# A change to a kernel

A Trainium2 kernel in raw Bass for eight cores. Each change is traced through the code before it is run; then its result is given, and at the end why.

## The reference

~~~python
import jax, jax.numpy as jnp
from jax import lax
import numpy as np
D_MODEL = 2048
BATCH = 8
SEQ = 2048
DEPTH = 1
CHUNK = 64
SUB_CHUNK = 16
N_SUB = CHUNK // SUB_CHUNK
A_HEADS = 8
A_HEAD_DIM = 128
A_WIDTH = A_HEADS * A_HEAD_DIM
B_HEADS = 4
B_KEY_DIM = 128
B_VAL_DIM = 256
B_KEY_WIDTH = B_HEADS * B_KEY_DIM
B_VAL_WIDTH = B_HEADS * B_VAL_DIM
GK_RANK = 16
GATE_LOGIT_NORMALIZER = 16.0
IN_WIDTH = 4 * A_WIDTH + 2 * B_KEY_WIDTH + 2 * B_VAL_WIDTH + GK_RANK + 2 * D_MODEL
FFN_HIDDEN = -(-(8 * D_MODEL) // (3 * 256)) * 256
N_MOD = 6
EPS = 1e-6
kernel_name = "hgrn2_gla_parallel_hybrid_adaln"
def _in_split_points():
    sizes = [A_WIDTH] * 4 + [B_KEY_WIDTH] * 2 + [B_VAL_WIDTH] * 2 + [GK_RANK, D_MODEL, D_MODEL]
    return [int(v) for v in np.cumsum(sizes)[:-1]]
def rmsnorm(x, w):
    x32 = x.astype(jnp.float32)
    y = x32 * lax.rsqrt(jnp.mean(x32 * x32, axis=-1, keepdims=True) + EPS)
    return (y * w.astype(jnp.float32)).astype(x.dtype)
def to_heads(t, n_heads):
    b, s, hd = t.shape
    return t.reshape(b, s, n_heads, hd // n_heads).transpose(0, 2, 1, 3)
def gated_head_rmsnorm(o, gate, w):
    b, h, t, dv = o.shape
    y = o * lax.rsqrt(jnp.mean(o * o, axis=-1, keepdims=True) + EPS) * w.astype(jnp.float32)
    y = y.transpose(0, 2, 1, 3).reshape(b, t, h * dv)
    return (y * jax.nn.silu(gate.astype(jnp.float32))).astype(gate.dtype)
def chunked_gated_linear_recurrence(q, k, v, g):
    out_dtype = v.dtype
    q, k, v, g = (t.astype(jnp.float32) for t in (q, k, v, g))
    bsz, nh, seq, dk = q.shape
    dv = v.shape[-1]
    nc = seq // CHUNK
    def to_chunks(t):
        return t.reshape(bsz, nh, nc, CHUNK, t.shape[-1]).transpose(2, 0, 1, 3, 4)
    sub_idx = jnp.arange(CHUNK) // SUB_CHUNK
    mask_off = sub_idx[None, :] < jnp.arange(N_SUB)[:, None]
    mask_diag = jnp.tril(jnp.ones((SUB_CHUNK, SUB_CHUNK), dtype=bool))
    eye_sub = jnp.eye(N_SUB, dtype=jnp.float32)
    def step(state, inp):
        qc, kc, vc, gc = inp
        b = jnp.cumsum(gc, axis=2)
        o_inter = jnp.einsum('bhid,bhde->bhie', qc * jnp.exp(b), state)
        bs = b.reshape(bsz, nh, N_SUB, SUB_CHUNK, dk)
        qs = qc.reshape(bsz, nh, N_SUB, SUB_CHUNK, dk)
        ks = kc.reshape(bsz, nh, N_SUB, SUB_CHUNK, dk)
        ref = jnp.concatenate([jnp.zeros_like(bs[:, :, :1, -1]), bs[:, :, :-1, -1]], axis=2)
        q_off = qs * jnp.exp(bs - ref[:, :, :, None, :])
        expo_off = jnp.where(mask_off[None, None, :, :, None],
                             ref[:, :, :, None, :] - b[:, :, None, :, :], -jnp.inf)
        k_off = kc[:, :, None] * jnp.exp(expo_off)
        a_off = jnp.einsum('bhsid,bhsjd->bhsij', q_off, k_off)
        expo_d = jnp.where(mask_diag[None, None, None, :, :, None],
                           bs[:, :, :, :, None, :] - bs[:, :, :, None, :, :], -jnp.inf)
        a_diag = jnp.sum(qs[:, :, :, :, None, :] * ks[:, :, :, None, :, :] * jnp.exp(expo_d), axis=-1)
        a_diag = jnp.einsum('bhsij,sr->bhsirj', a_diag, eye_sub).reshape(bsz, nh, N_SUB, SUB_CHUNK, CHUNK)
        attn = a_off + a_diag
        o_intra = jnp.einsum('bhsij,bhje->bhsie', attn, vc).reshape(bsz, nh, CHUNK, dv)
        b_last = b[:, :, -1]
        k_dec = kc * jnp.exp(b_last[:, :, None, :] - b)
        new_state = jnp.exp(b_last)[..., None] * state + jnp.einsum('bhjd,bhje->bhde', k_dec, vc)
        return new_state, o_inter + o_intra
    state0 = jnp.zeros((bsz, nh, dk, dv), jnp.float32)
    _, o = lax.scan(step, state0, (to_chunks(q), to_chunks(k), to_chunks(v), to_chunks(g)))
    o = o.transpose(1, 2, 0, 3, 4).reshape(bsz, nh, seq, dv)
    return o.astype(out_dtype) if out_dtype != jnp.float32 else o
def hybrid_mixer(h, lower_bound, w_in, w_gk2, b_gk2, a_norm_w, b_norm_w, w_up_a, w_up_b, w_o):
    proj = h @ w_in
    (qa, fa, ia, ga, qb, kb, vb, gb, gk_low, ma, mb) = jnp.split(proj, _in_split_points(), axis=-1)
    f = lower_bound + (1.0 - lower_bound) * jax.nn.sigmoid(fa.astype(jnp.float32))
    o_a = chunked_gated_linear_recurrence(
        to_heads(jax.nn.silu(qa), A_HEADS), to_heads(1.0 - f, A_HEADS),
        to_heads(ia, A_HEADS), to_heads(jnp.log(f), A_HEADS))
    y_a = gated_head_rmsnorm(o_a.astype(jnp.float32), ga, a_norm_w)
    gk = jax.nn.log_sigmoid((gk_low @ w_gk2 + b_gk2).astype(jnp.float32)) / GATE_LOGIT_NORMALIZER
    o_b = chunked_gated_linear_recurrence(
        to_heads(qb, B_HEADS) * (B_KEY_DIM ** -0.5), to_heads(kb, B_HEADS),
        to_heads(vb, B_HEADS), to_heads(gk, B_HEADS))
    y_b = gated_head_rmsnorm(o_b.astype(jnp.float32), gb, b_norm_w)
    merged = jax.nn.sigmoid(ma) * (y_a @ w_up_a) + jax.nn.sigmoid(mb) * (y_b @ w_up_b)
    return merged @ w_o
def swiglu(h, w_ffn_in, w_ffn_out):
    gate, up = jnp.split(h @ w_ffn_in, 2, axis=-1)
    return (jax.nn.silu(gate) * up) @ w_ffn_out
def setup_inputs(seed: int = 0) -> dict:
    key = jax.random.key(seed)
    ks = jax.random.split(key, 20)
    D, L = D_MODEL, DEPTH
    def nrm(k, shape, s):
        return jax.random.normal(k, shape, jnp.float32) * s
    return {
        "x": nrm(ks[0], (BATCH, SEQ, D), 1.0),
        "c": nrm(ks[1], (BATCH, D), 1.0),
        "w_ada": nrm(ks[2], (L, D, N_MOD * D), 0.5 * D ** -0.5),
        "b_ada": nrm(ks[3], (L, N_MOD * D), 0.01),
        "norm1_w": 1.0 + nrm(ks[4], (L, D), 0.02),
        "w_in": nrm(ks[5], (L, D, IN_WIDTH), D ** -0.5),
        "w_gk2": nrm(ks[6], (L, GK_RANK, B_KEY_WIDTH), GK_RANK ** -0.5),
        "b_gk2": nrm(ks[7], (L, B_KEY_WIDTH), 0.01),
        "lb_param": nrm(ks[8], (L + 1, A_WIDTH), 0.5),
        "a_norm_w": 1.0 + nrm(ks[9], (L, A_HEAD_DIM), 0.02),
        "b_norm_w": 1.0 + nrm(ks[10], (L, B_VAL_DIM), 0.02),
        "w_up_a": nrm(ks[11], (L, A_WIDTH, D), A_WIDTH ** -0.5),
        "w_up_b": nrm(ks[12], (L, B_VAL_WIDTH, D), B_VAL_WIDTH ** -0.5),
        "w_o": nrm(ks[13], (L, D, D), D ** -0.5),
        "norm2_w": 1.0 + nrm(ks[14], (L, D), 0.02),
        "w_ffn_in": nrm(ks[15], (L, D, 2 * FFN_HIDDEN), D ** -0.5),
        "w_ffn_out": nrm(ks[16], (L, FFN_HIDDEN, D), FFN_HIDDEN ** -0.5),
        "final_norm_w": 1.0 + nrm(ks[17], (D,), 0.02),
    }
def reference(x, c, w_ada, b_ada, norm1_w, w_in, w_gk2, b_gk2, lb_param, a_norm_w, b_norm_w,
              w_up_a, w_up_b, w_o, norm2_w, w_ffn_in, w_ffn_out, final_norm_w):
    lb_all = jnp.cumsum(jax.nn.softmax(lb_param.astype(jnp.float32), axis=0), axis=0)
    cond = jax.nn.silu(c)
    for l in range(DEPTH):
        mod = (cond @ w_ada[l] + b_ada[l])[:, None, :]
        sh1, sc1, gt1, sh2, sc2, gt2 = jnp.split(mod, N_MOD, axis=-1)
        h = rmsnorm(x, norm1_w[l]) * (1.0 + sc1) + sh1
        x = x + gt1 * hybrid_mixer(h, lb_all[l], w_in[l], w_gk2[l], b_gk2[l], a_norm_w[l], b_norm_w[l],
                                   w_up_a[l], w_up_b[l], w_o[l])
        h = rmsnorm(x, norm2_w[l]) * (1.0 + sc2) + sh2
        x = x + gt2 * swiglu(h, w_ffn_in[l], w_ffn_out[l])
    return rmsnorm(x, final_norm_w)
~~~

## The kernel

This version passes the check below. Parts that the changes do not touch are left out, as marked.

~~~python
import numpy as np
import concourse.bass as bass
import concourse.mybir as mybir
from concourse.bass_utils import run_bass_kernel_spmd
from contextlib import ExitStack
F32 = mybir.dt.float32
BF16 = mybir.dt.bfloat16
AF = mybir.ActivationFunctionType
ALU = mybir.AluOpType
D = 2048
T = 2048
ST = 1024
NST = T // ST
EPS = 1e-6
UNIT = 512
KB = 1024
NSLOT = 6
GK = 4
SM_BADA = 0
SM_N1 = 96
SM_N2 = 112
SM_NF = 128
SM_LB0 = 144
SM_LB1 = 152
SM_ANW = 160
SM_BNW = 161
SM_BGK = 163
SM_C = 167
SM_LO = 183
NSM = 184
KA = 10
TABLE = {AF.Tanh: 'S', AF.Silu: 'S', AF.Ln: 'L', AF.Exp: 'L'}
# ... lines 33 to 51 left out
    def cols(self, lo, hi, p0=None, parts=None):
        return Tl(self.base, self.name, self.off + lo * self.esz, hi - lo, self.dtype,
                  self.parts if parts is None else parts, self.p0 if p0 is None else p0, self.fixed, self.gran)
class Key:
    def __init__(self, ap, keys):
        self.ap, self.keys = ap, keys
# ... lines 58 to 60 left out
LAT = {'pe': 0.21, 'act': 0.12, 'dve': 0.10, 'pool': 0.15}
class Graph:
    def __init__(self, nc, es):
        self.nc, self.es = nc, es
        self.eng = {'pe': nc.tensor, 'act': nc.scalar, 'dve': nc.vector, 'pool': nc.gpsimd, 'sp': nc.sync}
        self.ops = []
        self.lastw = {}
        self.readers = {}
        self.K = 0.0
        self.nsem = 0
    def newsem(self, name):
        self.nsem += 1
        return self.es.enter_context(self.nc.semaphore(f"{name}_{self.nsem}"))
# ... lines 74 to 107 left out
    def schedule(self):
# ... lines 109 to 126 left out
        while left:
# ... lines 128 to 136 left out
            for o in cand[e]:
                if o.ready <= bt + 1e-9:
                    k = o.key
                    if e == 'act' and o.table is not None and o.table != table:
                        k += 7.0
                    if pk is None or k < pk:
# ... lines 143 to 145 left out
            cost = o.cost
            if e == 'act' and o.table is not None and o.table != table:
                cost += 1.3
                table = o.table
# ... lines 150 to 161 left out
            for s in o.succs:
                so = ops[s]
                so.npred -= 1
                r = o.end + (0.03 if (so.eng == e and e == 'pe') else lat)
                if so.eng == e and o.dsem is None and so.preds[o.idx] == 1:
                    r = o.end
                if so.preds[o.idx] == 0:
# ... lines 169 to 175 left out
    def emit(self):
# ... lines 177 to 181 left out
        for o in self.order:
# ... lines 183 to 185 left out
            for p, kind in o.preds.items():
                po = self.ops[p]
                if kind == 0 or (po.dsem is None and po.eng == e):
                    if kind == 0 or e == 'pe':
                        continue
# ... lines 191 to 215 left out
def build_nc(trace=None):
    nc = bass.Bass("TRN2", target_bir_lowering=False)
    def din(name, shape):
        return nc.dram_tensor(name, list(shape), F32, kind="ExternalInput").ap()
# ... lines 220 to 230 left out
    w_upb_d = din("w_upb_l", [16, 128, 1024])
    w_o_d = din("w_o_l", [16, 128, 2048])
    w_fi_d = din("w_fi_l", [88, 128, 2048])
    xn_d = din("x_next", [ST // 128, 128, D])
    scr_d = nc.dram_tensor("scr", [128, 2048], F32).ap()
    hn_d = nc.dram_tensor("h_next", [16, 128, ST], BF16).ap()
    w_fo_d = din("w_fo_l", [16, 128, 5632])
    outT = nc.dram_tensor("outT", [16, 128, T], F32, kind="ExternalOutput").ap()
    with ExitStack() as es:
        g = Graph(nc, es)
        SBb = es.enter_context(nc.sbuf_tensor("SB", [128, 207 * KB // 4], F32))
        PSb = [es.enter_context(nc.psum_tensor(f"PS{i}", [128, 512], F32)) for i in range(8)]
        def sb(off, n, dt, parts=128):
            return Tl(SBb, 'SB', off, n, dt, parts)
        def bank(i, dt=F32):
            return Tl(PSb[i], 'PS', 0, 512 if dt == F32 else 1024, dt, keys=(('PS', i),))
        o = 0
        def const(n, dt, gran=0):
            nonlocal o
            t = Tl(SBb, 'SB', o, n, dt, gran=gran)
            if gran:
                t = Tl(SBb, 'SB', o, n, dt, keys=None, gran=gran)
            o += (n * t.esz + 63) // 64 * 64
            return t
# ... lines 255 to 269 left out
        a2 = const(16, F32, gran=4)
        gt1h = const(16, F32, gran=4)
        bsc1 = const(16, F32, gran=4)
        alpha = const(8, F32, gran=4)
# ... lines 274 to 279 left out
        WOF = 16 * KB
        HT = 44 * KB
        MG = 76 * KB
        Y = 108 * KB
        Z = 140 * KB
        def ring(off, n, cols, dt):
            esz = 2 if dt == BF16 else 4
            tiles = [sb(off + i * cols * esz, cols, dt) for i in range(n)]
            st = [0]
            def nxt():
                st[0] += 1
                return tiles[(st[0] - 1) % n]
            return nxt
# ... lines 293 to 324 left out
        def dbank():
            dpos[0] += 1
            return dring[(dpos[0] - 1) % len(dring)]
        def sbank():
            spos[0] += 1
            return 4 + (spos[0] - 1) % 4
        wsem = [g.newsem("w") for _ in range(NSLOT)]
        wpos = [0]
        def isap(x):
            return isinstance(x, Tl)
        def act(out, in_, func, bias=None, scale=None, key=0.0):
            kw = {}
            if bias is not None:
                kw['bias'] = bias.ap if isap(bias) else bias
            if scale is not None:
                kw['scale'] = scale.ap if isap(scale) else scale
            aps = [x for x in (bias, scale) if isap(x)]
            n = in_.ncols
            cost = 0.19 + n * 0.000833 + 0.09 * len(aps)
            return g.op('act', lambda e: e.activation(out=out.ap, in_=in_.ap, func=func, **kw), reads=[in_] + aps,
                 writes=[out], cost=cost, key=key, table=TABLE.get(func))
        def tt(out, in0, in1, op, key=0.0, in1ap=None, outap=None, in0ap=None):
            return g.op('dve', lambda e: e.tensor_tensor(out=outap if outap is not None else out.ap,
                                                  in0=in0ap if in0ap is not None else in0.ap,
                                                  in1=in1ap if in1ap is not None else in1.ap, op=op),
                 reads=[in0, in1], writes=[out], cost=0.155 + in0.ncols * 0.00104, key=key)
        def hsum(out, in0, in1, op, key=0.0):
            g.op('dve', lambda e: e.tensor_tensor(out=out.ap, in0=in0.ap, in1=in1.ap, op=op),
                 reads=[in0, in1], writes=[out], cost=0.155 + in0.ncols * 0.00053, key=key)
        def ts(out, in0, s1, s2, op0, op1, key=0.0):
            aps = [x for x in (s1, s2) if isap(x)]
            v1 = s1.ap if isap(s1) else s1
            v2 = s2.ap if isap(s2) else s2
            g.op('dve', lambda e: e.tensor_scalar(out=out.ap, in0=in0.ap, scalar1=v1, scalar2=v2, op0=op0, op1=op1),
                 reads=[in0] + aps, writes=[out], cost=0.16 + in0.ncols * 0.00052 + 0.05 * len(aps), key=key)
        def stt(out, in0, s, in1, op0, op1, key=0.0, accum=None):
            aps = [s] if isap(s) else []
            v = s.ap if isap(s) else s
            kw = {'accum_out': accum.ap} if accum is not None else {}
            return g.op('dve', lambda e: e.scalar_tensor_tensor(out=out.ap, in0=in0.ap, scalar=v, in1=in1.ap, op0=op0, op1=op1, **kw),
                 reads=[in0, in1] + aps, writes=[out] + ([accum] if accum is not None else []),
                 cost=0.2 + in0.ncols * 0.00104 + (0.1 if accum is not None else 0), key=key)
        def copy(out, in_, key=0.0, eng='dve', outap=None, inap=None, n=None):
            n = in_.ncols if n is None else n
            if eng == 'dve':
                f = 0.00052 if in_.name == 'SB' else 0.00104
                g.op('dve', lambda e: e.tensor_copy(out=outap if outap is not None else out.ap,
                                                    in_=inap if inap is not None else in_.ap),
                     reads=[in_], writes=[out], cost=0.155 + n * f, key=key)
            else:
                act(out, in_, AF.Copy, key=key)
        def dma(q, out, in_, sem, reads=(), writes=(), nbytes=0, key=0.0, after=(), behind=()):
            oa = out.ap if hasattr(out, 'keys') else out
            ia = in_.ap if hasattr(in_, 'keys') else in_
            return g.op(q, lambda e: e.dma_start(out=oa, in_=ia), reads=list(reads), writes=list(writes), dsem=sem,
                        nbytes=nbytes, cost=0.6, key=key, after=after, behind=behind)
        def memset(t, v):
            g.op('dve', lambda e: e.memset(t.ap, v), writes=[t], cost=0.1 + t.ncols * 0.001)
        def mm(fns, reads, writes, cost, key=0.0):
            g.op('pe', fns, reads=reads, writes=writes, cost=cost, key=key)
        hold = []
        def wload(src, ncols, key=0.0, after=()):
            i = wpos[0] % NSLOT
            wpos[0] += 1
            t = sb(WOF + i * 4096, ncols, BF16)
            full = sb(WOF + i * 4096, 2048, BF16)
            dma('pool', t, src, wsem[i], writes=[full], nbytes=128 * ncols * 4, key=key - 20.0, after=list(after) + hold)
            return t
        def H(t, hf):
            if isinstance(t, tuple):
                return t[hf[0] // 512].cols(hf[0] % 512, hf[0] % 512 + hf[1]) if isinstance(hf, tuple) else t[hf]
            if isinstance(hf, tuple):
                return t.cols(hf[0], hf[0] + hf[1])
            return t.cols(hf * 512, hf * 512 + 512)
        def width(hf):
            return hf[1] if isinstance(hf, tuple) else 512
        def dense_half(w, acts, hf, evac, gk=GK):
            nk = len(acts)
            n = width(hf)
            p = bank(dbank()).cols(0, n)
            for k0 in range(0, nk, gk):
                ks = range(k0, min(nk, k0 + gk))
                fns = [(lambda e, k=k: e.matmul(p.ap, w.ap[:, k * 128:(k + 1) * 128], H(acts[k], hf).ap,
                                                start=(k == 0), stop=(k == nk - 1))) for k in ks]
                mm(fns, [w] + [H(acts[k], hf) for k in ks], [p], 0.000421 * n * len(ks))
                g.K += 0.000421 * n * len(ks)
            evac(hf, p)
        def dense(src, acts, evac, gk=GK):
            w = wload(src, len(acts) * 128)
            for hf in range(2):
                dense_half(w, acts, hf, evac, gk)
        wpairs, spairs, upos = [0], [0], [0]
        s_t, s_pos = [sb((32 + 2 * i) * KB, 1024, BF16) for i in range(4)], [0]
        def r_s():
            s_pos[0] += 1
            return s_t[(s_pos[0] - 1) % 4]
        r_so = ring(34 * KB, 4, 768, BF16)
        def ck(t, k, n=1):
            return t.cols(512 * k, 512 * (k + n))
        def cks(t, n):
            return [ck(t, k) for k in range(n)]
        def two(ts, k):
            st = (ts[k + 1].off - ts[k].off) // 2
            return sb(ts[k].off, 2 * st, BF16).ap.rearrange("p (n t) -> p n t", t=st)[:, :, 0:512]
        def bsums(b11, b12, b21, b22, o1, o2, o3, o4, ks, key=0.0):
            for o_, a, b in ((o1, b12, b11), (o2, b22, o1), (o4, b21, o2), (o3, b22, b12)):
                for k in ks:
                    g.op('dve', lambda e, o_=two(o_, k), a=two(a, k), b=two(b, k): e.tensor_tensor(out=o_, in0=a, in1=b, op=ALU.subtract),
                         reads=a[k:k + 2] + b[k:k + 2], writes=o_[k:k + 2], cost=0.7, key=key)
        def quarters(ts):
            n = len(ts) // 2
            return [[H(t, hf) for t in ts[n * i:n * i + n]] for i in range(2) for hf in range(2)]
        def product(p, w, t, n, first):
            for k0 in range(0, n, GK):
                m = min(GK, n - k0)
                fns = [(lambda e, k=k: e.matmul(p.ap, w.ap[:, k * 128:(k + 1) * 128], t[k].ap,
                                                start=(first and k == 0), stop=(k == n - 1), skip_group_check=True))
                       for k in range(k0, k0 + m)]
                mm(fns, [w.cols(k0 * 128, (k0 + m) * 128)] + t[k0:k0 + m] + ([] if first and k0 == 0 else [p]), [p],
                   0.2154 * m)
                g.K += 0.2154 * m
        def seven(srcs, n, bs, evs):
            r = wpairs[0] % 2
            w1_, w2_ = [], []
            for i, src in enumerate(srcs):
                if n == 4:
                    j = upos[0] % 4
# ... lines 452 to 471 left out
            for p, w, t, first, ev in ((x, a11, b11, True, evs[0]), (y, a12, b21, True, evs[1]), (z, s1, t1, True, evs[2]),
# ... lines 473 to 475 left out
                ev(p)
        def add_pair(f0, f1, srcs, n, bs, gate, last):
            sc = [gate(f) for f in (f0, f1)]
            xx = [[H(xres[f], hf) for hf in range(2)] for f in (f0, f1)]
            def dv(i, hf):
                def ev(p):
                    x = xx[i][hf]
                    return stt(x, p, sc[i], x, ALU.mult, ALU.add)
                return ev
            def fin(i, hf):
                def ev(p):
                    o_ = dv(i, hf)(p)
                    last(i, hf, o_)
                return ev
            seven(srcs, n, bs, (dv(0, 0), fin(0, 0), dv(1, 1), dv(0, 1), fin(0, 1), fin(1, 1), fin(1, 0)))
# ... lines 491 to 520 left out
        def sm(c0, n=1):
            return smalls.cols(c0, c0 + n)
# ... lines 523 to 528 left out
        ts(bsc1, sm(SM_BADA + 16, 16), 1.0, None, ALU.add, ALU.bypass)
        def col(t, i):
            return t.cols(i, i + 1)
        def ada_chunk(m, w, key):
            stt(w, w, 1.0, cond, ALU.mult, ALU.mult, accum=col(modr, m), key=key)
        def norm_finish(acc, rs, hf):
            accs = acc if isinstance(acc, list) else [acc]
            p = bank(sbank()).cols(0, width(hf))
            mm([lambda e, n=n, a=a: e.matmul(p.ap, onesD.ap, H(a, hf).ap, start=(n == 0), stop=(n == len(accs) - 1))
                for n, a in enumerate(accs)], [onesD] + [H(a, hf) for a in accs], [p], 0.0018 * width(hf) * len(accs))
            act(H(rs, hf), p, AF.Ln, bias=EPS)
            act(H(rs, hf), H(rs, hf), AF.Exp, scale=-0.5)
        parts = {'g0': sb(202 * KB, 1024, F32), 'f1': sb(Z + 24 * KB, 1024, F32), 'q1': sb(194 * KB, 1024, F32),
                 'g1': sb(198 * KB, 1024, F32), 'g4': sb(MG + 24 * KB, 1024, F32), 'g5': sb(MG + 28 * KB, 1024, F32),
                 'g2': sb(Z + 10 * KB, 1024, F32), 'g3': sb(Z + 14 * KB, 1024, F32),
                 'v0': sb(Y, 4096, F32), 'v1': sb(Y + 16 * KB, 4096, F32)}
        early = ('f1', 'q1', 'g1', 'g2', 'g3', 'g4', 'g5')
        wcol = {'f': 8, 'q': 0, 'g': 24}
        firsts = ('f0', 'q0', 'g0')
        startw = {}
        made = set()
        ccol = sb(206 * KB + 512, 16, BF16)
        def phaseA_first():
# ... lines 552 to 574 left out
            gate = {1: 8, 2: 11}
            banks = {n_: [bank(2 * j + hf) for hf in range(2)] for j, n_ in enumerate(firsts)}
            KB_ = 16 - KA
            mods = [(kc, i) for kc in range(16) for i in range(2)]
# ... lines 579 to 591 left out
            for n_ in firsts:
                wq.append((n_, 1, w_in_d[wcol[n_[0]]][:, KA * 128:], t))
            wpre = {3: 'f0', 5: 'q0', 7: 'g0'}
            wo, vo = [0], [0]
            order = []
# ... lines 597 to 614 left out
            wi = 0
            for n, (kc, i) in enumerate(mods):
                while wi < len(wq) and n >= nphase1 - 2 and td + 3.3 + wq[wi][2].shape[-1] * 512e-6 / 0.31 + 3.0 > wq[wi][3]:
                    seq.append(('w',) + wq[wi][:3])
                    td += wq[wi][2].shape[-1] * 512e-6 / 0.31
# ... lines 620 to 626 left out
            for x_ in seq:
                if x_[0] == 'w':
                    startload(*x_[1:])
                else:
# ... lines 631 to 637 left out
                    if i == 1:
                        for hf in range(2):
                            act(H(hT[kc], hf), H(xall[kc], hf), AF.Identity, bias=col(mod, kc), scale=col(a1, kc), key=-350)
                    if n == nphase1 - 1:
                        chunks(range(KA), 0, banks)
# ... lines 643 to 652 left out
        def modulate(kc, i, w):
# ... lines 654 to 659 left out
            else:
                p = col(modr, m)
                ada_chunk(m, w, -400 - g.K)
            if i == 0:
                ts(col(a1, kc), p, col(bsc1, kc), sm(SM_N1 + kc), ALU.add, ALU.mult, key=-400 - g.K)
            else:
                tt(col(mod, m), p, sm(SM_BADA + m), ALU.add, key=-400 - g.K)
        def chunks(kcs, kk, banks):
            for kc in kcs:
                for n_ in firsts:
                    w = startw[n_, kk][0][0]
                    for hf in range(2):
                        p = banks[n_][hf]
                        mm([lambda e, p=p, w=w, hf=hf, kc=kc, n_=n_: e.matmul(
                            p.ap, w.ap[:, (kc - kcs[0]) * 128:(kc - kcs[0] + 1) * 128], H(hT[kc], hf).ap,
                            start=(kc == 0 or n_ == 'g0' and kc == KA), stop=(kc == 15 or n_ == 'g0' and kc == KA - 1))], [w, H(hT[kc], hf)] + ([p] if kc else []), [p], 0.2154, key=-100 - g.K)
        def done_w():
            if dring[0] != 6:
                return
            for n_ in early:
                if (n_, 0) in startw and n_ not in made:
                    made.add(n_)
                    for hf in range(2):
                        dense_half(startw[n_, 0][0][0], hT[0:KA], hf, lambda hf, p, n_=n_: copy(H(parts[n_], hf), p, eng='act'))
            for n_ in ('v0', 'v1'):
                l_ = startw.get((n_, 2), [])
                if n_ not in made and len(l_) == (KA + 3) // 4:
                    made.add(n_)
                    vgroup(int(n_[1]), parts[n_], l_)
# ... lines 689 to 696 left out
        def stats_next(k):
            for i in (2 * k, 2 * k + 1):
                x = n_s()
                dma('sp', x, xn_d[i // 4, :, (i % 4) * 512:(i % 4) * 512 + 512], psem[i % 2], writes=[x], nbytes=1 << 18)
                acc_ = sqN.cols(8 * (i % 4) + i // 4, 8 * (i % 4) + i // 4 + 1)
                g.op('act', lambda e, x=x, acc_=acc_: e.activation(out=x.ap, in_=x.ap, func=AF.Square, accum_out=acc_.ap),
                     reads=[x], writes=[x, acc_], cost=0.75, key=8)
# ... lines 704 to 717 left out
        def apply_next(i):
            k, c0 = i % 16, i // 16 * 256
            x, o_ = n_x(), n_o()
            dma('sp', x, xT[k, :, ST + c0:ST + c0 + 256], psem[2 + i % 3], writes=[x], nbytes=1 << 17)
            tt(x, x, bank(6 + c0 // 512).cols(c0 % 512, c0 % 512 + 256), ALU.mult, key=8)
            act(o_, x, AF.Identity, bias=col(mod, k), scale=col(a1, k), key=8)
            dma('sp', hn_d[k, :, c0:c0 + 256], o_, osN[i % 2], reads=[o_], writes=[Key(None, (('DR', k),))], nbytes=1 << 16, key=8)
        def fetch_next():
            for i in range(4):
                dst = hT[4 * i].cols(0, 4096)
                dma('sp', dst.ap.rearrange("p (k t) -> p k t", k=4), hn_d[4 * i:4 * i + 4].rearrange("k p t -> p k t"),
                    xsem[i], reads=[Key(None, (('DR', k),)) for k in range(4 * i, 4 * i + 4)], writes=[dst], nbytes=1 << 20, key=-8)
        class Hd:
            pass
        def rr(t, c):
            return t.ap.rearrange("p (n t) -> p n t", t=c)
        def scan(dst, src, mask):
            g.op('dve', lambda e: e.tensor_tensor_scan(out=dst.ap, data0=mask.ap, data1=src.ap, initial=0.0,
                                                       op0=ALU.mult, op1=ALU.add),
                 reads=[mask, src], writes=[dst], cost=1.22)
        def kdec(h, hf, eb, C):
            n = 512 // C
            b0, b1 = H(h.B0, hf), H(h.B1, hf)
            tt(b1, b0, eb, ALU.mult, outap=rr(b1, C), in0ap=rr(b0, C),
               in1ap=rr(eb, C)[:, :, C - 1:C].broadcast_to([128, n, C]))
            e_ = h.ebl.cols(hf * n, hf * n + n)
            copy(e_, eb, outap=e_.ap.rearrange("p (n o) -> p n o", o=1), inap=rr(eb, C)[:, :, C - 1:C], n=n)
        hcount = [0]
        def newhead(ne):
            h = Hd()
            h.B0, h.B1, h.B2, h.B5 = r_B0(), r_B1(), r_B2(), r_B5()
            h.B4 = [r_B4() for _ in range(ne)]
            h.ebl = ebl_t[hcount[0] % 3]
            h.n = hcount[0]
            hcount[0] += 1
            return h
# ... lines 754 to 778 left out
        def frontA(i, h, pre={}):
            ebs = {}
            def ev_f(hf, p):
                th, b, eb, enb = r_th(), r_b(), r_eb(), r_enb()
                act(th, p, AF.Tanh, scale=0.5)
                act(b, th, AF.Ln, bias=col(alpha, i), scale=col(beta, i))
                scan(b, b, cm64)
                act(eb, b, AF.Exp)
                act(enb, b, AF.Exp, scale=-1.0)
                stt(H(h.B0, hf), th, 1.0, enb, ALU.subtract, ALU.mult)
                kdec(h, hf, eb, 64)
                ebs[hf] = eb
            def ev_q(hf, p):
                q = r_sq()
                act(q, p, AF.Silu)
                stt(H(h.B2, hf), q, col(nbeta, i), ebs[hf], ALU.mult, ALU.mult)
            def ev_g(hf, p):
                act(H(h.B4[0], hf), p, AF.Silu)
# ... lines 797 to 823 left out
        def frontB(i, h):
            ebs, enbs = {}, {}
            for hf in range(2):
                p = bank(dbank())
                mm([lambda e, p=p, hf=hf, w_=w_, n_=n_: e.matmul(p.ap, w_.ap[:, i * 128:(i + 1) * 128], gkl[hf].ap,
                                                                 start=(n_ == 0), stop=(n_ == 1))
                    for n_, w_ in enumerate((wg_hi, wg_lo))], [wg_hi, wg_lo, gkl[hf]], [p], 0.43)
                b, eb, enb = r_b(), r_eb(), r_enb()
                act(b, p, AF.Exp, bias=col(nbgk, i), scale=-1.0)
                act(b, b, AF.Ln, bias=1.0)
                scan(b, b, cm128)
# ... lines 835 to 837 left out
            def ev_k(hf, p):
                tt(H(h.B0, hf), p, enbs[hf], ALU.mult)
                kdec(h, hf, ebs[hf], 128)
            def ev_q(hf, p):
                stt(H(h.B2, hf), p, 128.0 ** -0.5, ebs[hf], ALU.mult, ALU.mult)
# ... lines 843 to 847 left out
        def tail(h, C, dv, vt, vcol, pers, nw, ychunks):
# ... lines 849 to 854 left out
            def stile(c):
                return r_S[(scount[0] + c // gs) % 3].cols((c % gs) * dv, (c % gs) * dv + dv)
            def sbf(c):
                return r_Sbf[(scount[1] + c // gs) % 4].cols((c % gs) * dv, (c % gs) * dv + dv)
            N = 2 * nch
            copy(stile(0), pers)
            for hf in range(2):
# ... lines 862 to 885 left out
                for c, ks in loc:
                    dst = pers if c == N - 1 else stile(c + 1)
                    stt(dst, stile(c), col(h.ebl, c), ks, ALU.mult, ALU.add)
                    if c % gs == gs - 1:
                        copy(r_Sbf[(scount[1] + c // gs) % 4], r_S[(scount[0] + c // gs) % 3])
# ... lines 891 to 926 left out
        ada_todo = []
        def ada_some(n, ld=None):
            for _ in range(n):
                if ada_todo:
                    m = ada_todo.pop(0)
                    ada_chunk(m, (ld or wload)(w_ada_d[m - 2 * KA], 2048), 4.0)
                    blk = m // 16
                    tt(col(mod, m), col(modr, m), sm(SM_BADA + m), ALU.add, key=4.0)
                    if blk == 2:
                        ts(col(gt1h, m - 32), col(mod, m), 0.5, None, ALU.mult, ALU.bypass, key=4.0)
                    if blk == 4:
                        ts(col(a2, m - 64), col(mod, m), 1.0, sm(SM_N2 + m - 64), ALU.add, ALU.mult, key=4.0)
        banks = phaseA_first()
        dma('pool', cst, cst_d[:, :], csem[2], writes=[cst], nbytes=384 * 512)
        ada_todo += list(range(32, 48)) + list(range(64, 80)) + list(range(48, 64)) + list(range(80, 96))
        for s in range(NST):
# ... lines 943 to 947 left out
            for i in range(8):
                if i not in hs:
                    hs[i] = newhead(1)
                    if s == 0 and i == 0:
                        frontA(0, hs[0], banks)
                        hs[1] = newhead(1)
# ... lines 954 to 958 left out
                tail(hs[i], 64, 128, vt, (i % 4) * 128, persA[i], SM_ANW, [yT[i]])
                if s == 0 and i > 0:
                    ada_some(2)
            parts.clear()
            gk_low(())
            for i in range(4):
                h = newhead(2)
                if i % 2 == 0:
                    vt = vgroup(2 + i // 2)
                if i == 3:
                    wpos[0] = 4
                frontB(i, h)
                if i == 3:
                    hq = quarters(hT)
                    ht1, ht2, ht4 = [cks(sb((76 + 8 * j) * KB, 4096, BF16), 8) for j in range(3)]
                    bsums(*hq, ht1, ht2, hq[1], ht4, range(0, 8, 2))
                    hbs = (hq[0], hq[2], hq[3], ht1, ht2, hq[1], ht4)
                tail(h, 128, 256, vt, (i % 2) * 256, persB[i], SM_BNW, [yT[8 + 2 * i], yT[9 + 2 * i]])
                if s == 0 and i < 3:
                    ada_some(4)
            if s + 1 < NST:
                dma('sp', scr_d[:, :], pers_all, csem[3], reads=[pers_all], writes=[scr_k], nbytes=1 << 20)
            ct = [sb(o_ * KB, 512, F32) for o_ in list(range(194, 202, 2)) + list(range(140, 156, 2))]
            if s:
                del ct[:4]
            cpos = [0]
            def ctile():
                cpos[0] += 1
                return ct[(cpos[0] - 1) % len(ct)]
            wpairs[0] = spairs[0] = 0
            dring[:] = [6, 7]
            upos[0] = 0
            def uload(src):
                i = upos[0] % 4
                upos[0] += 1
                dma('pool', sb(u[i].off, 1024, BF16), src, usem[i], writes=[u[i]], nbytes=1 << 19, key=-20.0)
                return sb(u[i].off, 1024, BF16)
            apos = [0]
            def aload(src, ncols):
                i = apos[0] % 2
                apos[0] += 1
                t = sb((156 + 4 * i) * KB, 2048, BF16)
                dma('pool', t, src, dsem[i], writes=[t], nbytes=1 << 20, key=-20.0)
                return t
            mops = {}
            def gates(c0, f):
                t = [[ctile() for hf in range(2)] for j in range(2)]
                def add(j, hf):
                    def ev(p):
                        tt(t[j][hf], p, t[j][hf], ALU.add)
                        act(t[j][hf], t[j][hf], AF.Tanh, scale=0.5)
                    return ev
                def cp(j, hf):
                    return lambda p: act(t[j][hf], p, AF.Copy)
                seven([w_in_d[c0 + j] for j in f], 8, hbs,
                      (cp(0, 0), add(0, 0), cp(1, 1), cp(0, 1), add(0, 1), add(1, 1), lambda p: act(t[1][0], p, AF.Tanh, scale=0.5)))
                return t
            ybs = []
            if s:
                for j, offs in enumerate((((178, 194), (196, 198), (200, 202)), ((156, 158), (160, 162), (40, 42)))):
                    yq = quarters(yT[8 * j:8 * j + 8])
                    y1, y2, y4 = [cks(sb(a * KB, 1024, BF16), 2) + cks(sb(b * KB, 1024, BF16), 2) for a, b in offs]
                    bsums(*yq, y1, y2, yq[1], y4, range(0, 4, 2))
                    ybs.append((yq[0], yq[2], yq[3], y1, y2, yq[1], y4))
            tm = [sb(204 * KB, 512, F32), sb(cm64.off, 512, F32)]
            def ups(w_d, f, bs, t, done):
                def cp(i):
                    return lambda p: act(tm[i], p, AF.Copy)
                def fin(j, hf, i=None):
                    def ev(p):
                        if i is not None:
                            tt(tm[i], p, tm[i], ALU.add)
                            p = tm[i]
                        stt(t[j][hf], t[j][hf], 1.0, p, ALU.add, ALU.mult)
                        done(j, hf)
                    return ev
                seven([w_d[j] for j in f], 4, bs, (cp(0), fin(0, 0, 0), cp(1), cp(0), fin(0, 1, 0), fin(1, 1, 1), fin(1, 0)))
            def merge_pair(i):
                f = (i, i + 8)
                ta = gates(56, f)
                if s and i < 7:
                    ups(w_upa_d, f, ybs[0], ta, lambda j, hf: None)
                tb = gates(72, f)
                def done(j, hf):
                    mops[f[j]] = tt(H(mg[f[j]], hf), ta[j][hf], tb[j][hf], ALU.add)
                if s:
                    if i == 7:
                        ups(w_upa_d, f, ybs[0], ta, lambda j, hf: None)
                    ups(w_upb_d, f, ybs[1], tb, done)
                    return
                ada_some(4 if i < 6 else 3, aload)
                for j in range(2):
                    w = uload(w_upa_d[f[j]])
                    for hf in range(2):
                        dense_half(w, yT[0:8], hf, lambda hf, p: stt(ta[j][hf], ta[j][hf], 1.0, p, ALU.add, ALU.mult))
                for j in range(2):
                    w = uload(w_upb_d[f[j]])
                    def ev(hf, p):
                        stt(tb[j][hf], tb[j][hf], 1.0, p, ALU.add, ALU.mult)
                        done(j, hf)
                    for hf in range(2):
                        dense_half(w, yT[8:16], hf, ev)
            for i in range(8):
                merge_pair(i)
            accD = sb(196 * KB, 1024, F32)
            rsD = sb(HT + 20 * KB, 1024, F32)
            d_q = ring(200 * KB, 3, 512, F32)
            d_t = ring(HT + 24 * KB, 4, 512, F32)
            B11, B21, T1, T2, B22, T3, T4 = [sb(HT + 8 * KB * i, 4096, BF16) for i in range(7)]
            h2 = [(ck(B11, k), ck(T3, k)) for k in range(8)] + [(ck(B21, k), ck(B22, k)) for k in range(8)]
            pops = {}
            def xload(fc, after=()):
                dma('sp', xres[fc], xT[fc, :, tok0:tok0 + ST], xsem[fc], writes=[xres[fc]], nbytes=1 << 19,
                    key=-40, after=after)
            def square(fc, hf):
                a_, x = H(accD, hf), H(xres[fc], hf)
                if hf not in seen:
                    seen.add(hf)
                    act(a_, x, AF.Square)
                    return
                q = d_q()
                act(q, x, AF.Square)
                tt(a_, a_, q, ALU.add)
            seen = set()
            def proj(fc, hfs, w):
                def ev(hf, p):
                    x = H(xres[fc], hf)
                    pops[fc] = stt(x, p, col(gt1h, fc), x, ALU.mult, ALU.add)
                    square(fc, hf)
                for hf in hfs:
                    dense_half(w, mg, hf, ev)
            def h2half(hf):
                norm_finish(accD, rsD, hf)
                for fc in range(16):
                    t_ = d_t()
                    tt(t_, H(xres[fc], hf), H(rsD, hf), ALU.mult)
                    if fc % 4 == 3:
                        ts(H(h2[fc], hf), t_, col(a2, fc), col(mod, 48 + fc), ALU.mult, ALU.add)
                    else:
                        act(H(h2[fc], hf), t_, AF.Identity, bias=col(mod, 48 + fc), scale=col(a2, fc))
            def h2sums():
                for o_, a, b, op in ((T1, T3, B11, ALU.subtract), (T2, B22, T1, ALU.subtract),
                                     (T4, B21, T2, ALU.subtract), (T3, B22, T3, ALU.subtract)):
                    for k in range(0, 8, 4):
                        hsum(ck(o_, k, 4), ck(a, k, 4), ck(b, k, 4), op)
            xload(6, [mops[12]])
            xload(7, [mops[13]])
            for fc in range(8, 12):
                xload(fc)
            mq = quarters(mg)
            mt = [cks(sb(o_ * KB, 4096, BF16), 8) for o_ in (44, 52, 68, 76)]
            for k in range(0, 8, 2):
                bsums(*mq, *mt, [k])
            mbs = (mq[0], mq[2], mq[3], *mt)
            def wextra(i, src, after=()):
                t = sb((92 + 4 * i) * KB, 2048, BF16)
                dma('pool', t, src, psem[6 + i], writes=[t], nbytes=1 << 20, key=-20.0, after=after)
                return t
            for n, (f0, f1) in enumerate(((6, 7), (8, 9), (10, 11), (0, 1), (2, 3))):
                def last(i, hf, o_):
                    pops[n] = o_
                    square((f0, f1)[i], hf)
                add_pair(f0, f1, [w_o_d[f0], w_o_d[f1]], 8, mbs, lambda f: col(gt1h, f), last)
                for fc in ((0, 1), (2, 3), (4, 5), (12, 13), (14, 15))[n]:
                    xload(fc, [pops[n]])
            def wfirst(off, i, src):
                t = sb(off * KB, 2048, BF16)
                dma('pool', t, src, rsem[i], writes=[t], nbytes=1 << 20, key=-20.0)
                return t
            wpos[0] = 0
            rest = (4, 5, 12, 13, 15, 14)
            dring[:] = [6, 7, 0, 1, 2]
            ws = [wextra(i, w_o_d[rest[i]], [pops[1 + i]]) for i in range(2)] + [wload(w_o_d[fc], 2048) for fc in rest[2:]]
            for hf in range(2):
                for i in range(6):
                    proj(rest[i], (hf,), ws[i])
                h2half(hf)
            dring[:] = [0, 1, 2, 3, 4, 5]
            dpos[0] = 0
            spos[0] = 2
            tail_ = s + 1 == NST
            acc3 = sb(84 * KB, 1024, F32)
            rs3 = sb((88 if tail_ else 40) * KB, 1024, F32)
            q3 = ring(92 * KB, 4, 512, F32)
            nexta = [0]
            def hidden(j, hc, hfs, wg, wu):
                for hf in hfs:
                    sg = u[hf]
                    dense_half(wg, h2, hf, lambda hf, p: act(sg, p, AF.Silu))
                    dense_half(wu, h2, hf, lambda hf, p: tt(actT[j][hf], p, sg, ALU.mult))
            def hidden_pair(j, hc):
                ua, ub, uc = u[wpairs[0] % 2], u[2], u[3]
                def c11(p):
                    tt(ua, p, ua, ALU.add)
                    act(ua, ua, AF.Silu)
                def c12(p):
                    tt(ub, p, ub, ALU.add)
                    act(ub, ub, AF.Silu)
                def c22(p):
                    tt(uc, p, uc, ALU.add)
                    tt(actT[j][1], uc, ub, ALU.mult)
                seven((w_fi_d[hc], w_fi_d[44 + hc]), 8, [cks(t, 8) for t in (B11, B21, B22, T1, T2, T3, T4)],
                      (lambda p: act(ua, p, AF.Copy), c11, lambda p: act(uc, p, AF.Copy), lambda p: act(ub, p, AF.Copy),
                       c12, c22, lambda p: tt(actT[j][0], p, ua, ALU.mult)))
            def asums(c, part):
                o11, o21, o22, o1, o2, o3, o4 = [t[c] for t in abs_]
                o12 = ck(a12_, c)
                if part & 1:
                    hsum(o1, o12, o11, ALU.subtract)
                    hsum(o2, o22, o1, ALU.subtract)
                    hsum(o4, o21, o2, ALU.subtract)
                if part & 2:
                    hsum(o3, o22, o12, ALU.subtract)
            def out_pair(q, f0, n, wsl):
                def last(i, hf, o_):
                    if q == 3 and hf == 0:
                        outsq(f0 + i, hf)
                add_pair(f0, f0 + 1, [w_fo_d[f][:, wsl] for f in (f0, f0 + 1)], n, abs_,
                         lambda f: col(mod, 80 + f), last)
            def outsq(fc, hf):
                x = H(xres[fc], hf)
                a_ = H(acc3, hf)
                t_ = q3() if fc else a_
                act(t_, x, AF.Square)
                if fc:
                    tt(a_, a_, t_, ALU.add)
            def ffn_out(q, fc, hfs, w):
                def ev(hf, p):
                    x = H(xres[fc], hf)
                    stt(x, p, col(mod, 80 + fc), x, ALU.mult, ALU.add)
                    if q == 3 and s + 1 < NST:
                        outsq(fc, hf)
                    elif q == 3:
                        a_ = H(acc3, hf)
                        t_ = q3().cols(0, width(hf)) if fc else a_
                        act(t_, x, AF.Square)
                        act(x, x, AF.Copy, scale=sm(SM_NF + fc), key=2.5)
                        if fc:
                            tt(a_, a_, t_, ALU.add)
                for hf in hfs:
                    dense_half(w, actT, hf, ev)
            def final(hf, late):
# ... lines 1201 to 1209 left out
                norm_finish(acc3, rs3, hf)
                for f0, nf in ((3, 3), (6, 5), (0, 3), (11, 5)) if n == 512 else ((3, 3), (6, 5), (11, 5), (0, 3)):
                    pl = f0 == 3 or (n == 512 and f0 == 0)
                    xs = [H(xres[fc], hf) for fc in range(f0, f0 + nf)]
                    base = xres[f0].cols(0, nf * 1024).ap.rearrange("p (f t) -> p f t", t=1024)[:, :, c0:c0 + n]
                    rsb = H(rs3, hf).ap.rearrange("p (f t) -> p f t", f=1).broadcast_to([128, nf, n])
                    g.op('pool' if pl else 'dve',
                         lambda e, base=base, rsb=rsb: e.tensor_tensor(out=base, in0=base, in1=rsb, op=ALU.mult),
                         reads=xs + [H(rs3, hf)], writes=xs, cost=0.155 + nf * n * (0.0027 if pl else 0.00104), key=late)
                    dma('sp', outT[f0:f0 + nf, :, tok0 + c0:tok0 + c0 + n].rearrange("f p t -> p f t"), base,
                        osm[f0], reads=xs, nbytes=512 * n * nf, key=late)
            def next_some(n):
                for _ in range(n if not tail_ else 0):
                    if nexta[0] < 16:
                        stats_next(nexta[0])
                    elif nexta[0] < 80:
                        apply_next(nexta[0] - 16)
                    nexta[0] += 1
                    if nexta[0] == 16:
                        rows_next()
            def qload(src, ncols):
                t = sb(199 * KB, 2048, BF16)
                dma('pool', t, src, dsem[0], writes=[t], nbytes=1 << 20, key=-20.0)
                return t
            for q in range(4):
# ... lines 1235 to 1243 left out
                def lastw(fc, off, key):
                    t = sb(off, nk * 128, BF16)
                    dma('pool', t, src[fc], qsem[fc], writes=[t], nbytes=nk << 16, key=key)
                    return t
                wsl = slice(h0 * 128, (h0 + nk) * 128)
                src = [w_fo_d[fc][:, wsl] for fc in range(16)]
                if q == 3 and tail_:
                    wq = [lastw(0, 40 * KB, 0.0)]
                spairs[0] = 0 if q else 1
                s_pos[0] = (1 - 3 * (nk - 1 - (0 if q else 3))) % 4
                js = [c + nh * i for c in range(nh) for i in range(2)]
                if q == 0:
                    w6 = [wextra(i, w_fi_d[44 * i]) for i in range(2)]
                    w6 += [wfirst(32, 4, w_fi_d[js[1]]), wfirst(36, 5, w_fi_d[44 + js[1]])]
                    w6 += [wfirst(40 if s else 24, 6, w_fi_d[js[2]]), wfirst(28, 3, w_fi_d[44 + js[2]])]
# ... lines 1259 to 1261 left out
                    h2sums()
                for n, j in enumerate(js):
                    if q or n > 2:
                        hidden_pair(j, h0 + j)
                    if n % 2 and not (q == 3 and tail_):
                        asums(n // 2, 1 if late else 3)
                    if s == 0 and q == 0 and n > 1:
                        ada_some(1, qload)
                    next_some(2 if q else 0)
                if late and not tail_:
                    for c in range(nh):
                        asums(c, 2)
# ... lines 1274 to 1313 left out
def _colchunks(W):
    K, N = W.shape
    return np.ascontiguousarray(W.reshape(K // 128, 128, N // 128, 128).transpose(2, 1, 0, 3)).reshape(N // 128, 128, (K // 128) * 128)
def _pcol(v):
    return np.ascontiguousarray(v.reshape(-1, 128).T)
def make_consts():
    ident = np.eye(128, dtype=np.float32)
    j = np.arange(128)[:, None]
    i = np.arange(128)[None, :]
    m64 = ((j // 64 == i // 64) & (j <= i)).astype(np.float32)
    m128 = (j <= i).astype(np.float32)
    return np.concatenate([ident, m64, m128], axis=1)
def prep_inputs(x, c, w_ada, b_ada, norm1_w, w_in, w_gk2, b_gk2, lb_param, a_norm_w, b_norm_w,
# ... lines 1327 to 1336 left out
    wgk2 = np.tile(f(w_gk2)[0], (8, 1))
# ... lines 1338 to 1376 left out
_NC_CACHE = {}
def kernel(**inputs):
    in_maps = prep_inputs(**inputs)
    if "nc" not in _NC_CACHE:
        _NC_CACHE["nc"] = build_nc()
    nc = _NC_CACHE["nc"]
    res = run_bass_kernel_spmd(nc, in_maps, core_ids=list(range(8)))
    out = np.empty((8, T, D), np.float32)
    for b in range(8):
        out[b] = res.results[b]["outT"].reshape(D, T).T
    return out
~~~

## The check

Each version is built for the chip and then run in the instruction-level simulator with its race detector on. The run must end, and the outputs must be finite and agree with the reference within bounds. A version can fail by a data race, a semaphore race, a deadlock, NaN or inf, wrong values, a read of memory that it has not written, or a refusal by the build. The simulator fills memory that was never written with NaN and refuses most reads of bytes that still belong to an earlier tile.

## Change 1, to the kernel above

~~~diff
--- before.py
+++ after.py
@@ -1036,17 +1036,18 @@
             def merge_pair(i):
                 f = (i, i + 8)
                 ta = gates(56, f)
-                if s and i < 7:
+                if s and 0 < i < 7:
                     ups(w_upa_d, f, ybs[0], ta, lambda j, hf: None)
                 tb = gates(72, f)
                 def done(j, hf):
                     mops[f[j]] = tt(H(mg[f[j]], hf), ta[j][hf], tb[j][hf], ALU.add)
-                if s:
-                    if i == 7:
+                if s and i < 7:
+                    if i == 0:
                         ups(w_upa_d, f, ybs[0], ta, lambda j, hf: None)
                     ups(w_upb_d, f, ybs[1], tb, done)
                     return
-                ada_some(4 if i < 6 else 3, aload)
+                if s == 0:
+                    ada_some(4 if i < 6 else 3, aload)
                 for j in range(2):
                     w = uload(w_upa_d[f[j]])
                     for hf in range(2):
~~~

### Trace

1. Hunk, line by line. `if s and i < 7` becomes `if s and 0 < i < 7`: in pass s = 1, pair 0 no longer runs `ups(w_upa_d ...)` between the two `gates` calls. `if s:` / `if i == 7` becomes `if s and i < 7:` / `if i == 0`: pair 0 runs ups A after `gates(72, f)`, and pair 7 no longer returns early. `ada_some` gains `if s == 0:`. With s = 1, i = 7 the code reaches the dense loops: `uload` slots u[0..3] with usem, `dbank` banks 6 and 7, yT[0:16], ta, tb, mg[7], mg[15].

2. Runs of `merge_pair`. For s = 0, every i takes two gates, `ada_some`, then the dense loops, unchanged. For s = 1: i = 0 does gates A, gates B, ups A, ups B. i = 3 does gates A, ups A, gates B, ups B, as before. i = 7 does gates A, gates B, then four `uload`s with eight `dense_half` calls.

3. Pair 0: does holding ta across `gates(72, f)` exhaust the `ct` ring? The list is 4 tiles from range(194, 202, 2) plus 8 from range(140, 156, 2), 12 in all; `if s: del ct[:4]` leaves 8. gates A takes four (140 to 146 KB), gates B takes four (148 to 154 KB). The next take that reuses 140 KB is in pair 1, after pair 0's `done`. ta is intact, and the delayed ups A works on the right tiles.

4. Does the removed `ada_some` for s = 1 leave modulation columns unset? `ada_todo` is filled once, with 64 entries, and every printed call in the second pass is behind `s == 0`. Pair 7 in pass 1 made no such call before either, since it returned. Nothing is lost.

5. Pair 7 in pass 1, banks and slots. Two weights per up-projection give four `uload`s; `upos[0]` just continues, and each `dma` registers `writes=[u[i]]` with `usem[i]`. `dring[:] = [6, 7]` is set on both passes. `dense_half` registers its reads and its bank as writes with the graph. The lines of `emit` and `seven` are partly left out, so the waits themselves are not seen; the accesses are all declared.

6. Pair 7 in pass 1, contents of the moving operand. `dense_half(w, yT[0:8], hf, ...)` needs plain yT. What is in yT then? In the `if s:` block: `yq = quarters(yT[8 * j:8 * j + 8])`, with n = 4, so yq[0] = tiles 0..3 half 0, yq[1] = tiles 0..3 half 1, yq[2] = tiles 4..7 half 0, yq[3] = tiles 4..7 half 1. These are `H` views of the tiles, not copies. Then `bsums(*yq, y1, y2, yq[1], y4, range(0, 4, 2))`.

7. In `bsums(b11, b12, b21, b22, o1, o2, o3, o4, ...)`, b12 = yq[1] and o3 = yq[1]. The last entry of its loop is `(o3, b22, b12)` with `ALU.subtract`: yq[1] := yq[3] - yq[1], in place. For k = 0 and 2 this covers tiles 0..3. So after the block, half 1 of yT[0..3] holds yT[4..7] minus yT[0..3]; for j = 1 the same goes for yT[8..11]. Does any later line restore them? None of the printed ones does before `merge_pair`, and the `ybs` entry deliberately carries yq[1] as a difference operand. In pass 0 no `bsums` touches yT, so the dense path is right there.

8. Effect by hand, s = 1, i = 7. hf = 0 reads yq[0] and yq[2], both untouched: right. hf = 1 reads chunks 0..3 as b22 - b12 instead of b12, and chunks 4..7 correctly. Both up-projections of f = 7 and 15 are therefore wrong for tokens 1536..2047. `done` puts them in mg[7] and mg[15] half 1. All numbers are finite, and the bytes were written by declared ops, so neither NaN nor an unwritten read arises.

9. Is the error large enough? The operand error is b22 - 2·b12 over half the contraction, larger than the signal itself. Two of the 16 feature chunks of mg are wrong on a quarter of all tokens. Through w_o and gt1 (about 0.3) that gives x an rms error of several hundredths on every channel of those tokens, with peaks well above; the FFN adds to it. Rounding noise is far smaller.

10. `mops[12]` and `mops[13]` come from pairs 4 and 5, still set by `ups` and `done`, so the later `xload` calls keep their predecessors.

11. Weighing: the reordering of pair 0 is harmless. Pair 7's dense path reads yT after its in-place subtraction, on every schedule, since program-order dependences put `bsums` first. No race, hang or refusal shows in the printed lines. Forecast: finite outputs that disagree with the reference for tokens 1536 to 2047.

Verdict before the run: it gives wrong values (chance of passing: 4 in 100).

### Result

The version gave wrong values.

~~~text
output 0 (8, 2048, 2048): relative error 4.300e-02 (under 2e-2 is asked for); farthest at (1, 1598, 1970): 0.9146570563316345 for -0.397208034992218
~~~

## Trying a fix

Steps 6 to 8 found it: pair 7 reads the overwritten `yq[1]`. Token 1598, channel 1970, where the message is farthest off, lies in their 1536..2047; 4.300e-02 exceeds 2e-2. Plain half 1 must return before those dense reads; subtracting again in place needs no space.

~~~diff
--- before.py
+++ after.py
@@ -1049,4 +1049,8 @@
                 if s == 0:
                     ada_some(4 if i < 6 else 3, aload)
+                else:
+                    for yb in ybs:
+                        for k in range(4):
+                            tt(yb[5][k], yb[2][k], yb[5][k], ALU.subtract)
                 for j in range(2):
                     w = uload(w_upa_d[f[j]])
~~~

`b22 - (b22 - b12)` gives `b12` back, for `yT[0..3]` and `yT[8..11]`, after the last `ups` has read the differences and before `dense_half` reads the tiles. All accesses are declared through `tt`, so the graph should order them. The double subtraction adds bf16 rounding to one half for two feature chunks, small beside 2e-2. Eight more vector operations change the schedule; no new memory is taken. A pass is likely. Chance of passing: 92 in 100.

The patched version passed the check.

The run confirms that restoring `yT` lets pair 7's dense path give values within bounds; the patched version was not run on a chip. The patch cures the fault and keeps both of the change's moves. Its price is eight added subtractions and the exact bf16 value of `yq[1]`, which is rounded twice. Separate storage for o3, as `mt` gives `mg`, would avoid both, but its room is not shown.

## Why change 1 failed

Tiles reached through views hold plain data only until an in-place update, unless that update is undone: `quarters` returns views, and `bsums` in the `if s:` block gets `yq[1]` as both b12 and o3.

Before the change, every pair of the second pass read these tiles only through `ups`, where `ybs` carries `yq[1]` as a difference, and then returned.

A chip would give wrong values too: the arithmetic is wrong whatever the timing (not run).

The trace in hindsight. Step 7 decided it, by matching `yq[1]` against both b12 and o3; steps 6 and 8 gave the path and the affected tokens, and these hold.

The size in step 9 was an estimate; 4.300e-02 against 2e-2 settles that it was large enough. Steps 5 and 11 leaned on declared dependences whose handling in `emit` and `seven` is partly left out. The patch leaned on such dependences too, and the lines of `Graph` that build them are left out; its passing run supports the order. Step 3's clearance of pair 0 is supported by the patched version, which keeps that order and passes.

To carry over. When an edit sends one iteration down another branch, check whether that branch reads operands which an earlier block has overwritten in place, here through the views in `yq[1]`, passed as both input and output.
